# A change to a kernel

A Trainium2 kernel in raw Bass. Each change is traced through the code before it is run; then its result is given, and at the end why.

## The inputs

From the reference program:

~~~python
D_MODEL = 1024
BATCH = 1
SEQ = 256
DEPTH = 2
RET_HEADS = 4
RET_DK = 64
RET_DV = 128
RET_CHUNK = 128
RET_THETA = 10000.0
DSA_HEADS = 8
DSA_KV_HEADS = 2
DSA_DH = 64
DSA_ROT = DSA_DH // 4
ROPE_THETA = 500000.0
IDX_HEADS = 4
IDX_DH = 64
IDX_ROT = IDX_DH // 4
TOPK_MAX = 256
Q_BLOCK = 128
GLA_HEADS = 4
GLA_DK = 64
GLA_DV = 128
GLA_RANK = 16
GLA_TAU = 16.0
GLA_CHUNK = 64
N_BRANCH = 3
RMS_EPS = 1e-6
RET_W = RET_HEADS * RET_DV
DSA_W = DSA_HEADS * DSA_DH
GLA_W = GLA_HEADS * GLA_DV
IN_WIDTH = sum(w for _, w in IN_SPLITS)
CTX_LEN = 256
GRID_W = 64
ROPE_BASE = 10000.0
NORM_EPS = 1e-6
NEG_INF = -1e30
A_HEADS = 8
A_KV_HEADS = 2
A_HEAD_DIM = 64
A_WIDTH = A_HEADS * A_HEAD_DIM
A_KV_WIDTH = A_KV_HEADS * A_HEAD_DIM
WINDOW = 128
A_BLOCK = 128
B_GROUPS = 8
B_WIDTH = D_MODEL // 2
B_GROUP_DIM = B_WIDTH // B_GROUPS
CHUNK = 128
EVEN_MIX = A_WIDTH + B_WIDTH
EVEN_IN = A_WIDTH + 2 * A_KV_WIDTH + 2 * B_WIDTH + EVEN_MIX
C_HEADS = 16
C_NOPE = 64
C_ROPE = 32
C_V = 64
def setup_inputs(seed=0):
    out = dict(first_inputs(seed))
    for name, value in second_inputs(seed + 1).items():
        if name != "x":
            out[name + "_2"] = value
    return out
def setup_inputs(seed=0):
    import zlib
    import numpy as np
    out = dict(_drawn_inputs(seed))
    spreads = {}
    factors = {'pre_norm': 5.281,
     'post_norm': 8.0,
     'gla_w_lr': 8.0,
     'gla_b_lr': 8.0,
     'w_br_dsa': 3.219,
     'ctx_2': 3.865,
     'norm_g_2': 4.465,
     'b_ada_2': 4.242,
     'sink0_2': 8.0,
     'gm_ln_g_2': 8.0,
     'gm_ln_b_2': 8.0,
     'gm_bs_2': 8.0,
     'q_norm_2': 8.0,
     'w_qb_2': 2.836,
     'kv_norm_2': 8.0}
    for name, (base, spread) in spreads.items():
        noise = np.random.default_rng([zlib.crc32(name.encode()), seed]).standard_normal(out[name].shape)
        drawn = base * np.exp(spread * noise) if base else spread * noise
        out[name] = __import__('jax').numpy.asarray(drawn.astype(out[name].dtype))
    for name, factor in factors.items():
        out[name] = (out[name] * factor).astype(out[name].dtype)
    return out
~~~

## The kernel

This version passes the check below. Parts that the changes do not touch are left out, as marked.

~~~python
from contextlib import ExitStack
import numpy as np
import concourse.bass as bass
from concourse import mybir
from concourse.alu_op_type import AluOpType as ALU
F32 = mybir.dt.float32
F32R = mybir.dt.float32r
I32 = mybir.dt.int32
U8 = mybir.dt.uint8
ACT = mybir.ActivationFunctionType
AX = mybir.AxisListType.X
P = 128
D = 1024
KD = D // P
S = 256
TT = S // P
# ... lines 17 to 22 left out
RING = 3
SLOT = 4096
# ... lines 25 to 33 left out
MERGES = 6
# ... lines 35 to 42 left out
SLOT1 = {_n: _s for _n, _, _s in RING1}
# ... lines 44 to 66 left out
E_WIDE = ("e_g0", "e_g1", "e_o0", "e_o1")
# ... lines 68 to 102 left out
    def __init__(self, units, before=None):
# ... lines 104 to 228 left out
def build(nc, x, weights, cols, k1, gmask, ident_in, wlr, context, k2, gate_in, out):
    ctx = ExitStack()
    with ctx:
# ... lines 232 to 240 left out
        ring_low = first_of("ring_low", [P, RING, SLOT], F32R)
        ring = sb("ring", [P, RING, SLOT])
        X = first_of("X", [P, TT + CT, D])
        sb("x_rows", [P, TT, D])
        xhi1 = sb("xhi1", [P, KD, S], F32R)
# ... lines 246 to 268 left out
        xlo1 = sb1("xlo1", [P, KD, S], F32R)
        merge_high = first_of("merge_high", [P, KD, 512], F32R)
# ... lines 271 to 294 left out
        out_high = first_of("out_high", [P, 2, KD, 512], F32R)
# ... lines 296 to 314 left out
        glaT = dsaqkv[:].rearrange("p t c -> p (t c)")[:, 0:1024].rearrange("p (k s) -> p k s", k=4)
# ... lines 316 to 377 left out
        ova = sbo("ova", [P, NT, D])
# ... lines 379 to 381 left out
        y_hi, y_lo = xhi1, hT2_low[:, :, S:2 * S]
# ... lines 383 to 408 left out
        def event(name):
            if name not in E_:
                E_[name] = sem(name)
            return E_[name]
        pro = Units([(f"{s}ada{m}", (2, 3, 0, 1)[m]) for m in range(SHIFTS) for s in ("s_", "")])
        lay1 = []
        for l in range(DEPTH):
            lay1.append(Units(units_of_layer1(l), lay1[-1] if lay1 else pro))
        le = Units(units_of_layer_e(), lay1[-1])
# ... lines 418 to 421 left out
        PLAIN = [(l, m) for l in range(DEPTH) for m in range(MERGES) if not summed_on_pe(l, m)]
# ... lines 423 to 425 left out
        def chunk2(name):
            return [n for n, _, _ in CH2].index(name)
        SLOT2 = {name: (BASE2 + at) % RING for name, _, at in CH2}
        BEFORE1 = [sum(m % RING == p for m in range(SHIFTS)) for p in range(RING)]
        PER1 = [sum(p == q for q in SLOT1.values()) for p in range(RING)]
        BEFORE2 = [BEFORE1[p] + DEPTH * PER1[p] for p in range(RING)]
        def arrived1(eng, name, l):
            p = SLOT1[name]
            at = [n for n, _ in CH1].index(name)
            eng.wait_ge(slot_full[p], 16 * (BEFORE1[p] + l * PER1[p] + sum(SLOT1[n] == p for n, _ in CH1[:at + 1])))
        def previous1(name):
            at = [n for n, _ in CH1].index(name)
            return [n for n, _ in CH1[:at] if SLOT1[n] == SLOT1[name]][-1:]
        def landed_count(name):
            return BEFORE2[SLOT2[name]] + sum(SLOT2[n] == SLOT2[name] for n, _, _ in CH2[:chunk2(name) + 1])
        def arrived2(eng, name):
            eng.wait_ge(slot_full[SLOT2[name]], 16 * landed_count(name))
        def previous(name):
            return [n for n, _, _ in CH2[:chunk2(name)] if SLOT2[n] == SLOT2[name]][-1:]
# ... lines 445 to 447 left out
        def step_heads(g):
            t, heads = E_UNITS[2 * g]
            return t, slice(heads[0], E_UNITS[2 * g + 1][1][-1] + 1)
        def e_which(name):
            return 2 if name[3] == "g" else 3
        def out_piece(h, i):
# ... lines 454 to 459 stand in the diff
        def piece1(q):
            name, i, _ = PIECES1[q]
            return name, i, ring[:, SLOT1[name], i * PIECE:(i + 1) * PIECE]
        def merge_piece(m, i):
            slot = SLOT1[f"merge{m}"]
            c = slice(i * 1024, (i + 1) * 1024)
            return ring[:, slot, c], merge_high[:, 2 * i:2 * i + 2, :].rearrange("p k c -> p (k c)"), ring_low[:, slot, c]
        def merge_count(l, m, i):
            return 4 * (sum(MERGES - f for f in SPLIT_FROM[:l]) + m - SPLIT_FROM[l]) + i + 1
        def next_half(l, g):
            n = g - 5
            m, t = n // 2, n % 2
            return (m, t) if SPLIT_FROM[l] <= m < MERGES and n >= 0 else None
        def piece1_used(eng, q, l):
            if q + 1 in ENDS1:
                name, i, _ = PIECES1[q]
                filled(eng, lay1[l], ("gq", "gk")[i // 4] if name == "gla_qk" else f"{name}1")
            else:
                eng.wait_ge(event("piece1_used"), l * INNER1 + (q + 1 - sum(e <= q for e in ENDS1)))
        def piece(q):
            name, i = E_SPLIT[q // SPLIT_PIECES], q % SPLIT_PIECES
            c = slice(i * 1024, (i + 1) * 1024)
            return name, i, ring[:, SLOT2[name], c], ring_low[:, SLOT2[name], c]
        def wide_piece(j, i):
            c = slice(i * 1024, (i + 1) * 1024)
            slot = SLOT2[E_WIDE[j]]
            if E_WIDE[j] == "e_g1" and i < 2:
                return ring[:, slot, c], whi[:, i, :], ring_low[:, slot, c]
            buf = wide_late if j == len(E_WIDE) - 1 else wide
            return (ring[:, slot, c], buf[:, 2 * i:2 * i + 2, :].rearrange("p k c -> p (k c)"), ring_low[:, slot, c])
        def last_piece(q):
            h, i = q // 4, q % 4
            slot = SLOT2[f"o_o{h}"]
            c = slice(i * 1024, (i + 1) * 1024)
            if h == 0:
                whole = ring_low[:, SLOT2["adah5"], c]
            else:
                whole = wide[:, 4 + 2 * i:6 + 2 * i, :].rearrange("p k c -> p (k c)") if i < 2 else evv_high[:, i - 2, :]
            return ring[:, slot, c], whole, ring_low[:, slot, c]
# ... lines 499 to 516 left out
        def filled(eng, u, name):
            b, n = u.count(name)
            eng.wait_ge(bank_full[b], n + 1)
            return bank[b]
        def emptied(eng, u, name):
            b, n = u.count(name)
            eng.wait_ge(bank_free[b], n + 2)
# ... lines 524 to 529 left out
        def _(sp):
            def load(n, slot, width):
                sp.dma_start(ring[:, slot, 0:width], weights[n][:, 0:width]).then_inc(slot_full[slot], 16)
            sp.dma_start(col[:], cols).then_inc(event("col_in"), 16)
            for c in range(RING):
                load(c, c, CH0[c][1])
                if c == 1:
                    sp.dma_start(X[:, 0:TT, :], x.rearrange("(t p) d -> p t d", p=P)).then_inc(event("x_in"), 16)
            for c in range(RING, len(CH0)):
                filled(sp, pro, f"s_ada{c - RING}")
                load(c, c % RING, CH0[c][1])
            for l in range(DEPTH):
                for c, (name, width) in enumerate(CH1):
                    if c < RING and l == 0:
                        filled(sp, pro, f"s_ada{len(CH0) - RING + c}")
                    elif c < RING:
                        filled(sp, lay1[l - 1], ("out00", "out10", "out11")[c])
                    for old in previous1(name):
                        if old in SPLIT1:
                            sp.wait_ge(event("lo1_ready"), l * len(PIECES1) + SPLIT1[old])
                        elif old.startswith("ada") and not summed_on_pe(l, int(old[3])):
                            sp.wait_ge(event("ada_sum"), sum_number(l, int(old[3])))
                        else:
                            filled(sp, lay1[l], last1(old))
                    slot = SLOT1[name]
                    sp.dma_start(ring[:, slot, 0:width],
                                 weights[l * len(CH1) + (len(CH0) + c)][:, 0:width]).then_inc(slot_full[slot], 16)
                    if name == "merge5":
                        filled(sp, lay1[l], "do1")
                        sp.dma_start(gate_bias, gate_in[2 * l]).then_inc(event("gate_in"), 16)
                        sp.dma_start(post_row, gate_in[2 * l + 1]).then_inc(event("gate_in"), 16)
            last2 = {name: (le, "gs3" if name == "e_ws" else "s_" + name if name[0] == "a" else
                            f"eout{NT - 1}{name[3]}" if name[2] == "o" else
                            f"{name}{NT - 1}" if name[2] == "g" else f"{name}{E_ORDER[-1]}") for name, _, _ in CHE}
            last2.update({n: (lo, unit) for n, unit in (("o_kv", f"o_kv{NT - 1}"), ("o_q", "o_q1"), ("o_kvb", f"ov{NT - 1}1"),
                                                        ("o_qb", "oqb12"), ("o_g0", "o_g01"), ("o_g1", "o_g11"))})
            filled(sp, lay1[-1], "br111")
            sp.dma_start(X[:, TT:NT, :], context.rearrange("(t p) d -> p t d", p=P)).then_inc(event("ctx_in"), 16)
            for c, (name, width, _) in enumerate(CH2):
                if c < RING:
                    filled(sp, lay1[-1], ("out00", "out10", "out11")[c])
                for old in previous(name):
                    if old.startswith("adah"):
                        sp.wait_ge(event("ada_sum"), SUMS1 + int(old[4]) - 3)
                    else:
                        filled(sp, last2[old][0], last2[old][1])
                load(BASE2 + c, SLOT2[name], width)
                if name == "o_q":
                    filled(sp, le, f"eout{NT - 1}0")
                    sp.dma_start(gate_bias2, gate_in[2 * DEPTH]).then_inc(event("gate_in"), 16)
                if c == RING - 1:
                    sp.wait_ge(event("x_ready"), (DEPTH + 1) * TT)
                    sp.dma_start(kk[:], k2[:, 0:N_K2]).then_inc(event("kk_in"), 16)
            sp.wait_ge(event("x2_ready"), NT)
            sp.dma_start(fing, k2[:, N_K2:N_K2 + D]).then_inc(event("fing_in"), 16)
            for t in range(TT):
                sp.wait_ge(event("out_left"), t + 1)
                sp.dma_start(out[0, t * P:(t + 1) * P, 0:512], Y2[:, t, 0:512]).then_inc(stored, 16)
            sp.wait_ge(stored, 16 * 2 * TT)
# ... lines 589 to 591 left out
        def _(pe):
# ... lines 593 to 598 left out
            def ada_rows(u, name, slot):
                ps = begin(u, "s_" + name)
                for k in range(KD):
                    g = k % 4
                    mm = pe.matmul(ps[GROUP * g:GROUP * (g + 1), :], cst[:, k, :], ring[:, slot, k * 512:(k + 1) * 512],
# ... lines 604 to 616 left out
            def ada1(l, m):
                if summed_on_pe(l, m):
                    ada(lay1[l], f"ada{m}", msum[m % 2])
                else:
                    ada_summed(lay1[l], f"ada{m}", msum[m % 2], sum_number(l, m))
# ... lines 622 to 629 left out
            def project(u, name, slot, t, width):
                ps = begin(u, name)
                for k in range(KD):
                    mm = pe.matmul(ps[:, 0:width], hT[:, k, t * P:(t + 1) * P],
                                   ring[:, slot, k * width:(k + 1) * width],
                                   start=(k == 0), stop=(k == KD - 1))
                done(u, name, mm)
            def project_split(name, l, part=None):
                for q, (n, i, width) in enumerate(PIECES1):
                    if n != name or (part is not None and part != i // (KD // 2)):
                        continue
                    if i == 0:
                        for t in range(TT):
                            begin(lay1[l], f"{name}{t}")
                    pe.wait_ge(event("lo1_ready"), l * len(PIECES1) + (q + 1))
                    rows = PIECE // width
                    for t in range(TT):
                        o = bank[lay1[l].at[f"{name}{t}"][0]]
                        for j in range(rows):
                            k = i * rows + j
                            hi, low = xhi1[:, k, t * P:(t + 1) * P], xlo1[:, k, t * P:(t + 1) * P]
                            at = slice(j * width, (j + 1) * width)
# ... lines 652 to 701 left out
            for l in range(DEPTH):
# ... lines 703 to 706 left out
                slot = landed("idx")
# ... lines 708 to 852 left out
                def merge_half(m, t):
                    for i in (2 * t, 2 * t + 1):
                        pe.wait_ge(event("merge_low"), merge_count(l, m, i))
                        for r in range(TT):
                            o = begin(u, f"merge{m}{r}") if i == 0 else bank[u.at[f"merge{m}{r}"][0]]
                            for k in (2 * i, 2 * i + 1):
                                hi, low = xhi1[:, k, r * P:(r + 1) * P], xlo1[:, k, r * P:(r + 1) * P]
                                whole, rest = merge_high[:, k, :], ring_low[:, SLOT1[f"merge{m}"], k * 512:(k + 1) * 512]
                                for n, (a, b) in enumerate(((hi, whole), (hi, rest), (low, whole))):
                                    mm = pe.matmul(o[:, :], a, b, start=(k == 0 and n == 0), stop=(k == KD - 1 and n == 2))
                            if i == 3:
                                done(u, f"merge{m}{r}", mm)
                    if t == 0:
                        mm.then_inc(event("merge_half"), 1)
                def gap(g):
# ... lines 868 to 886 left out
                    if g == 12:
                        turn_branch("glaT", glag, "gla_ready")
# ... lines 889 to 891 left out
                for name in ("ret_g", "dsa_g", "gla_g") + tuple(f"merge{m}" for m in range(MERGES)):
                    split = name[0:5] == "merge" and int(name[5]) >= SPLIT_FROM[l]
                    slot = None if name in SPLIT1 or split else landed(name)
                    for t in range(TT):
                        if name in SPLIT1:
                            project_split(name, l, t)
                        elif split:
                            merge_half(int(name[5]), t)
                        else:
                            project(u, f"{name}{t}", slot, t, 512)
                        gap(g)
                        g += 1
                    if name.startswith("merge"):
                        m = int(name[5])
                        if summed_on_pe(l, m):
                            ada_rows(u, f"ada{m}", landed(f"ada{m}"))
                        if 0 < m <= SHIFTS:
                            ada1(l, m - 1)
# ... lines 910 to 919 stand in the diff
                            done(u, f"br{b}{t}{h}", mm)
                for t in range(TT):
                    pe.wait_ge(event("y_ready"), l * TT + (t + 1))
                    for h in range(2):
                        ps = begin(u, f"yT{t}{h}")
# ... lines 925 to 930 left out
                for t in range(TT):
                    for h in range(2):
                        emptied(pe, u, f"yT{t}{h}")
                    for h in range(2):
                        ps = begin(u, f"out{t}{h}")
                        for k in range(KD):
                            if (t, h, k) == (1, 1, KD // 2):
                                if l + 1 < DEPTH:
                                    turn_x1(l + 1, 0)
                                else:
# ... lines 941 to 947 stand in the diff
                                mm = pe.matmul(ps[:, :], a, b, start=(k == 0 and m == 0), stop=(k == KD - 1 and m == 2))
                        done(u, f"out{t}{h}", mm)
            def landed2(name):
                arrived2(pe, name)
                return SLOT2[name]
            def project_wide(u, name, j, t):
                ps = begin(u, name)
                for k in range(KD):
                    if k % 2 == 0:
                        pe.wait_ge(event("wide_low"), 4 * j + k // 2 + 1)
                    hi, low = xhi[:, k, t * P:(t + 1) * P], xlo[:, k, t * P:(t + 1) * P]
                    at = slice((k % 2) * 512, (k % 2) * 512 + 512)
                    _, whole, rest = wide_piece(j, k // 2)
                    for n, (a, b) in enumerate(((hi, whole[:, at]), (hi, rest[:, at]), (low, whole[:, at]))):
                        mm = pe.matmul(ps[:, :], a, b, start=(k == 0 and n == 0), stop=(k == KD - 1 and n == 2))
                done(u, name, mm)
            def gates_e(j):
                ps = begin(le, f"e_g0{j}")
                for k in range(KD):
# ... lines 967 to 969 left out
                    whole, rest = wide[:, k, j * P:(j + 1) * P], ring_low[:, SLOT2["e_g0"], at:at + P]
                    for n, (a, b) in enumerate(((whole, xhi), (rest, xhi), (whole, xlo))):
                        mm = pe.matmul(ps[:, :], a, b[:, k, :], start=(k == 0 and n == 0), stop=(k == KD - 1 and n == 2))
                done(le, f"e_g0{j}", mm)
            def project2(u, name, slot, t, width):
                ps = begin(u, name)
                for k in range(KD):
                    mm = pe.matmul(ps[:, 0:width], hT2[:, k, t * P:(t + 1) * P],
                                   ring[:, slot, k * width:(k + 1) * width], start=(k == 0), stop=(k == KD - 1))
# ... lines 979 to 989 left out
            slot = landed2("e_kv")
            for i, t in enumerate(E_ORDER):
# ... lines 992 to 994 left out
                project2(u, f"e_kv{t}", slot, t, 256)
            for q in range(len(E_SPLIT) * SPLIT_PIECES):
# ... lines 997 to 1002 left out
                for n, t in enumerate(E_ORDER):
# ... lines 1004 to 1008 left out
                    for k in range(2 * i, 2 * i + 2):
                        at = slice((k % 2) * 512, (k % 2) * 512 + 512)
                        hi, lo_ = xhi[:, k, t * P:(t + 1) * P], xlo[:, k, t * P:(t + 1) * P]
                        whole, rest = whi[:, q % 2, at], piece(q)[3][:, at]
                        for m, (a, b) in enumerate(((hi, whole), (hi, rest), (lo_, whole))):
# ... lines 1014 to 1075 left out
            for g in range(E_STEPS):
# ... lines 1077 to 1104 left out
                if g in E_SPATIAL:
                    slot = landed2("e_ws")
# ... lines 1107 to 1137 left out
            def gates_turned(n):
                slot = landed2(f"o_g{n}")
# ... lines 1140 to 1155 left out
            slot = landed2("o_kvb")
# ... lines 1157 to 1169 left out
            slot = landed2("o_qb")
# ... lines 1171 to 1207 left out
            def project_last(t, i, first, last):
# ... lines 1209 to 1211 left out
                for k in range(first, last):
# ... lines 1213 to 1216 left out
                    _, whole, rest = last_piece(4 * h + k // 2)
                    hi, low = y_hi[:, k, t * P:(t + 1) * P], y_lo[:, k, t * P:(t + 1) * P]
# ... lines 1219 to 1240 left out
        def _(act):
# ... lines 1242 to 1265 left out
            def scale_x1(l, t):
# ... lines 1267 to 1273 left out
                ins.then_inc(free(lay1[l], f"xT{t}0"), 1)
# ... lines 1275 to 1294 left out
            for l in range(DEPTH):
# ... lines 1296 to 1311 left out
                def high(first, last):
                    for q in range(first, last):
# ... lines 1314 to 1318 left out
                        act.activation(whi1[:, q % BUFFERS, :], w, ACT.Copy).then_inc(event("hi1_ready"), 1)
                for t in range(TT):
# ... lines 1321 to 1323 left out
                    act.activation(xhi1[:, :, c], hT[:, :, c], ACT.Copy).then_inc(event("xhi1_ready"), 1)
# ... lines 1325 to 1397 left out
                def merge_halves_high(g):
# ... lines 1399 to 1401 left out
                    if t == 0:
                        arrived1(act, f"merge{m}", l)
                    if m == SPLIT_FROM[l]:
                        filled(act, u, "gla_g1")
                    elif t == 0:
                        act.wait_ge(event("merge_half"), (merge_count(l, m - 1, 0) - 1) // 4 + 1)
                    else:
                        filled(act, u, f"merge{m - 1}1")
                    for i in (2 * t, 2 * t + 1):
                        w, whole, _ = merge_piece(m, i)
                        act.activation(whole, w, ACT.Copy).then_inc(event("merge_high"), 1)
# ... lines 1413 to 1416 left out
                for name in ("ret_g", "dsa_g", "gla_g") + tuple(f"merge{m}" for m in range(MERGES)):
                    for t in range(TT):
                        merge_halves_high(g)
                        if name[0] == "m":
# ... lines 1421 to 1423 left out
                            for r in ((t,) if m < SPLIT_FROM[l] else (0, 1) if t else ()):
                                copy_out(u, f"{name}{r}", G[:, r, m * 512:(m + 1) * 512], func=ACT.Copy if m < 3 else ACT.Sigmoid)
# ... lines 1426 to 1450 left out
                        if g == 12:
                            branch_out("glaT", glaT)
                            for r in range(TT):
                                emptied(act, u, f"merge2{r}")
                                act.activation(G[:, r, 0:1536], G[:, r, 0:1536], ACT.Sigmoid).then_inc(event("g_sig"), 1)
                        if g == 13:
                            branch_out("dsaT", dsaT)
                        g += 1
# ... lines 1459 to 1474 stand in the diff
                        settle()
                        if 2 * t + h:
                            act.wait_ge(event("o_ssq"), (l * TT + t) * 2 + h)
                        act.activation(o_sq, ps[:, :], ACT.Square, accum_out=st[:, 72 + 2 * t + h:73 + 2 * t + h]).then_inc(event("o_ssq"), 1)
                    act.wait_ge(event("o_part"), l * TT + (t + 1))
                    act.wait_ge(event("o_ssq"), (l * TT + t) * 2 + 2)
                    act.activation(st[:, 78 + t:79 + t], st[:, 73 + 2 * t:74 + 2 * t], ACT.Sqrt, scale=1.0 / D,
# ... lines 1482 to 1485 left out
                    elif t == 0:
# ... lines 1487 to 1490 left out
            def copy_rows(u, name, dst, ps, func=ACT.Copy, **more):
                act.activation(dst, ps, func, **more).then_inc(free(u, name), 1)
            u = le
            def rows_high(t):
                emptied(act, u, f"xT{t}0")
                emptied(act, u, f"xT{t}1")
                act.activation(xhi[:, :, t * P:(t + 1) * P], hT2[:, :, t * P:(t + 1) * P], ACT.Copy).then_inc(event("xhi_ready"), 1)
# ... lines 1498 to 1502 left out
            def split_high(q):
                name, i, w, _ = piece(q)
# ... lines 1505 to 1508 left out
                act.activation(whi[:, q % 2, :], w, ACT.Copy).then_inc(event("hi_ready"), 1)
            def wide_high(j, i):
# ... lines 1511 to 1517 left out
                w, whole, _ = wide_piece(j, i)
                act.activation(whole, w, ACT.Copy).then_inc(event("wide_high"), 1)
            def mixed_high(t):
                ps = filled(act, u, f"eyT{t}")
                act.activation(xhi[:, 4:KD, t * P:(t + 1) * P], ps[:, :].rearrange("p (k c) -> p k c", k=4),
                               ACT.Copy).then_inc(event("yhi_ready"), 1)
            def attended_high(t):
                emptied(act, u, f"eo{t}")
                c = slice(t * P, (t + 1) * P)
                act.activation(xhi[:, 0:4, c], egT[:, :, c], ACT.Copy).then_inc(event("ea_high"), 1)
# ... lines 1528 to 1534 left out
            for t in E_ORDER:
                ps = filled(act, u, f"e_kv{t}")
                step(act.activation(eqk[:, t, 512:640], ps[:, 0:P], ACT.Copy))
# ... lines 1538 to 1667 left out
            def last_high(q):
# ... lines 1669 to 1672 left out
                w, whole, _ = last_piece(q)
                act.activation(whole, w, ACT.Copy).then_inc(event("last_high"), 1)
            def values_high(j):
                emptied(act, u, f"mo{j}")
                act.activation(y_hi[:, j, :], hT2[:, j, 0:S], ACT.Copy).then_inc(event("oy_high"), 1)
# ... lines 1678 to 1694 left out
            for t in range(TT):
# ... lines 1696 to 1702 left out
                act.activation(st2[:, 8 + t:9 + t], st2[:, n - 1:n], ACT.Sqrt, scale=1.0 / D,
# ... lines 1704 to 1706 left out
                act.activation(Y2[:, t, 512:1024], Y2[:, t, 512:1024], ACT.Copy,
# ... lines 1708 to 1711 left out
        def _(pool):
# ... lines 1713 to 1718 left out
            whole = ti[:, 0, :].rearrange("p (t c) -> p t c", t=TT)
# ... lines 1720 to 1725 left out
            for dst, quarter in ((sinT, 0.0), (cosT, 0.25)):
# ... lines 1727 to 1732 left out
                for n, part in enumerate(TWO_PI):
                    if n > 0:
                        settle()
                    step(pool.tensor_scalar(whole, turn[:], part, None, ALU.mult))
                    settle()
                    step(pool.tensor_tensor(dst[:], ang[:] if n == 0 else dst[:], whole, ALU.subtract))
# ... lines 1739 to 1745 left out
            for l in range(DEPTH):
                u = lay1[l]
                def rotate(v, half, f0, heads):
# ... lines 1749 to 1755 left out
                    step(pool.tensor_tensor(x1, T[0], T[1], ALU.subtract))
# ... lines 1757 to 1772 left out
                emptied(pool, u, "gk")
                for i in range(1, len(LEVELS)):
                    pool.wait_ge(event("gexp"), l * 8 + i)
                    if i >= 3:
# ... lines 1777 to 1782 stand in the diff
                settle()
                step(pool.tensor_tensor(y1, T[0], T[1], ALU.subtract))
                step(pool.tensor_tensor(y2, T[2], T[3], ALU.add))
            u = le
# ... lines 1787 to 1831 left out
        def _(dve):
# ... lines 1833 to 1851 left out
            def mod_sum(slot, rows, v, bias=None):
                for k in range(KD):
                    w = ring[:, slot, k * 512:(k + 1) * 512]
                    if k == 0 and bias is None:
                        step(dve.tensor_scalar(rows, w, cst[:, k, v:v + 1], None, ALU.mult))
                    elif k == 0:
# ... lines 1858 to 1875 left out
            def norm_x1(l, t):
                dve.wait_ge(event("x_ssq"), l * TT + (t + 1))
                dve.tensor_scalar(st[:, 2 + t:3 + t], st[:, t:t + 1], 1.0 / D, EPS, ALU.mult, ALU.add).then_inc(event("x_var"), 1)
# ... lines 1879 to 1888 left out
            def scale_x1(l, t):
# ... lines 1890 to 1895 left out
                ins.then_inc(free(lay1[l], f"xT{t}1"), 1)
# ... lines 1897 to 1904 left out
            def norm_x2(n, order, parts, part):
                first, last = parts[part]
                dve.wait_ge(event("h2_ssq"), NT * n + last)
# ... lines 1908 to 1925 left out
            for l in range(DEPTH):
# ... lines 1927 to 1938 left out
                def low(first, last):
                    for q in range(first, last):
                        dve.wait_ge(event("hi1_ready"), l * len(PIECES1) + (q + 1))
                        dve.tensor_tensor(wlo1[:, q % BUFFERS, :], piece1(q)[2], whi1[:, q % BUFFERS, :],
                                          ALU.subtract).then_inc(event("lo1_ready"), 1)
                for t in range(TT):
                    dve.wait_ge(event("xhi1_ready"), l * TT + (t + 1))
                    c = slice(t * P, (t + 1) * P)
                    dve.tensor_tensor(xlo1[:, :, c], hT[:, :, c], xhi1[:, :, c], ALU.subtract).then_inc(event("xlo1_ready"), 1)
# ... lines 1948 to 1966 left out
                def scores(t, pieces):
                    n = P * (t + 1)
                    first = 0 if t == 0 else P
# ... lines 1970 to 2054 left out
                def gla_take(i):
                    kind = LEVELS[i]
                    for r in range(2):
                        ps = filled(dve, u, f"g{i}_{r}")
                        if kind == "cross":
                            dve.tensor_copy(AT[:, r, 2], ps[:, 0:2 * P].rearrange("p (j c) -> p j c", j=2)).then_inc(free(u, f"g{i}_{r}"), 1)
# ... lines 2061 to 2069 left out
                        ins.then_inc(free(u, f"g{i}_{r}"), 1)
# ... lines 2071 to 2074 left out
                def chunk_sum(m):
                    if not summed_on_pe(l, m):
                        arrived1(dve, f"ada{m}", l)
# ... lines 2078 to 2080 left out
                        mod_sum(SLOT1[f"ada{m}"], msum[m % 2], conds(l, m)[0], bias)
# ... lines 2082 to 2103 left out
                for name in ("ret_g", "dsa_g", "gla_g") + tuple(f"merge{m}" for m in range(MERGES)):
                    for t in range(TT):
                        if name in SPLIT1:
                            low(48 + 4 * g, min(52 + 4 * g, len(PIECES1)))
                        if next_half(l, g):
                            m, half = next_half(l, g)
                            for i in (2 * half, 2 * half + 1):
                                w, whole, rest = merge_piece(m, i)
                                dve.wait_ge(event("merge_high"), merge_count(l, m, i))
                                dve.tensor_tensor(rest, w, whole, ALU.subtract).then_inc(event("merge_low"), 1)
                        if name[0:5] == "merge" and t == 0 and int(name[5]) > 0:
# ... lines 2115 to 2121 left out
                        for i in (g - 5, g - 4) if g in (5, 7, 9) else ():
                            tq, heads = DSA_UNITS[i]
                            n, nh = P * (tq + 1), len(heads)
                            first = 0 if tq == 0 else P
# ... lines 2126 to 2129 left out
                            dve.scalar_tensor_tensor(lv, ps[:, :].rearrange("p (h n) -> p h n", h=nh), 0.125,
                                                     sc[:, first:first + n].unsqueeze(1).broadcast_to([P, nh, n]),
# ... lines 2132 to 2146 left out
                            filled(dve, u, "do1")
                            dve.wait_ge(event("dexp"), l * 6 + 6)
                            step(dve.reciprocal(st[:, 80:96], sm[:].rearrange("p t h -> p (t h)")))
                            gated("do", st[:, 80:96], 8, dsag, "dsa_ready", 2)
                        g += 1
# ... lines 2152 to 2165 stand in the diff
                for b in range(3):
                    for t in range(TT):
                        for h in range(2):
                            name = f"br{b}{t}{h}"
                            ps = filled(dve, u, name)
                            gv = G[:, t, b * D + h * 512:b * D + h * 512 + 512]
# ... lines 2172 to 2175 left out
                            emptied(dve, u, name)
                            emptied(dve, u, f"br{b - 1}{t}{h}")
                            settle()
                            ins = dve.tensor_tensor(yv, yv, gv, ALU.add)
                            if b == 2 and h == 1:
# ... lines 2181 to 2188 stand in the diff
                        ps = filled(dve, u, f"yT{t}{h}")
# ... lines 2190 to 2200 stand in the diff
                        for i in range(2):
                            emptied(dve, u, f"gb{i}")
                        c = slice(h * 512, (h + 1) * 512)
                        dve.wait_ge(event("o_ssq"), (l * TT + t) * 2 + h + 1)
                        dve.tensor_tensor(Y[:, t, c], ps[:, :], gpb[:, c], ALU.mult).then_inc(free(u, f"out{t}{h}"), 1)
                        if h == 0:
                            dve.tensor_scalar(st[:, 76 + t:77 + t], st[:, 72 + 2 * t:73 + 2 * t], 1.0 / D, EPS,
# ... lines 2208 to 2223 left out
                    elif t == 0:
# ... lines 2225 to 2233 left out
            def add_half(u, name, t, h, v, tmp):
                ps = filled(dve, u, f"{name}{t}{h}")
                c = slice(h * 512, (h + 1) * 512)
# ... lines 2237 to 2243 left out
            def rows_low(i):
                dve.wait_ge(event("xhi_ready"), i + 1)
                c = slice(E_ORDER[i] * P, (E_ORDER[i] + 1) * P)
                dve.tensor_tensor(xlo[:, :, c], hT2[:, :, c], xhi[:, :, c], ALU.subtract).then_inc(event("xlo_ready"), 1)
            def split_low(q):
                _, _, w, rest = piece(q)
                dve.wait_ge(event("hi_ready"), q + 1)
                dve.tensor_tensor(rest, w, whi[:, q % 2, :], ALU.subtract).then_inc(event("lo_ready"), 1)
            def wide_low(j, i):
                dve.wait_ge(event("wide_high"), 4 * j + i + 1)
                w, whole, rest = wide_piece(j, i)
                dve.tensor_tensor(rest, w, whole, ALU.subtract).then_inc(event("wide_low"), 1)
# ... lines 2256 to 2271 left out
            for t in range(NT):
# ... lines 2273 to 2275 left out
                dve.tensor_scalar(evv[:, t, :], evv[:, t, :], st2[:, 12 + t:13 + t], None, ALU.subtract).then_inc(event("ln_c"), 1)
# ... lines 2277 to 2315 left out
            def attended_low(t):
                dve.wait_ge(event("ea_high"), t + 1)
                c = slice(t * P, (t + 1) * P)
                dve.tensor_tensor(xlo[:, 0:4, c], egT[:, :, c], xhi[:, 0:4, c], ALU.subtract).then_inc(event("ea_low"), 1)
# ... lines 2320 to 2330 left out
            def mixed_low(t):
# ... lines 2332 to 2334 left out
                dve.tensor_tensor(xlo[:, 4:KD, c], ps[:, :].rearrange("p (k c) -> p k c", k=4),
                                  xhi[:, 4:KD, c], ALU.subtract).then_inc(free(u, f"eyT{t}"), 1)
# ... lines 2337 to 2470 left out
            def last_low(q):
                w, whole, rest = last_piece(q)
                dve.wait_ge(event("last_high"), q + 1)
                dve.tensor_tensor(rest, w, whole, ALU.subtract).then_inc(event("last_low"), 1)
            def values_low(j):
                dve.wait_ge(event("oy_high"), j + 1)
                dve.tensor_tensor(y_lo[:, j, :], hT2[:, j, 0:S], y_hi[:, j, :], ALU.subtract).then_inc(event("oy_low"), 1)
# ... lines 2478 to 2492 left out
            for t in range(TT):
                for i, (at, width) in enumerate(O_PIECES[t]):
# ... lines 2495 to 2504 left out
                    if i == len(O_PIECES[t]) - 2:
# ... lines 2506 to 2511 left out
                        dve.tensor_scalar(st2[:, 5 + t:6 + t], ssq, 1.0 / D, EPS, ALU.mult, ALU.add).then_inc(event("f_part"), 1)
# ... lines 2513 to 2566 left out
    for name, width, _ in CH2:
# ... lines 2568 to 2647 left out
~~~

## The check

Each version is built for the chip and then run in the instruction-level simulator with its race detector on. The run must end, and the outputs must be finite and agree with the reference within bounds. A version can fail by a data race, a semaphore race, a deadlock, NaN or inf, wrong values, a read of memory that it has not written, or a refusal by the build. The simulator fills memory that was never written with NaN and refuses most reads of bytes that still belong to an earlier tile. The race detector takes semaphore waits and drains, with what follows from them, as order. Queue order serves between TensorE's matmuls and transposes, except in the row-tile case below; on another engine it does not order a compute instruction's write after an earlier compute instruction's read, whatever the distance. It also counts as data races, when nothing orders them, two engines on one PSUM bank and 32-partition quadrant, reads included; two matmuls from different row tiles of one tiling mode into one bank and quadrant; and two Pool instructions in which different Q7 cores both read or both write the same 16 partitions, the cores being counted from each operand's start partition. A wait on an engine's compute instruction covers its earlier compute instructions. Most reads of SBUF or PSUM bytes last written under another tensor's name are refused, padding included.

## Change 1, to the kernel above

~~~diff
--- before.py
+++ after.py
@@ -454,6 +454,11 @@
             slot = SLOT1[f"out{h}"]
             c = slice(i * 1024, (i + 1) * 1024)
             return (ring[:, slot, c], out_high[:, h, 2 * i:2 * i + 2, :].rearrange("p k c -> p (k c)"), ring_low[:, slot, c])
+        def branch_piece(i):
+            slot = SLOT1["br2"]
+            c = slice(i * D, (i + 1) * D)
+            return ring[:, slot, c], merge_high[:, 2 * i:2 * i + 2, :].rearrange("p k c -> p (k c)"), ring_low[:, slot, c]
+        glaT_high, glaT_low = xhi1[:, 0:4, :], xlo1[:, 0:4, :]
         SPLIT1 = {name: q + 1 for q, (name, _, _) in enumerate(PIECES1)}
         ENDS1 = sorted([*SPLIT1.values(), SPLIT1["gla_qk"] - 4])
         INNER1 = len(PIECES1) - len(ENDS1)
@@ -910,10 +915,20 @@
                 for b, name in enumerate(("retT", "dsaT", "glaT")):
                     slot = landed(f"br{b}")
                     for t in range(TT):
-                        emptied(pe, u, f"{name}{t}")
+                        if b == 2:
+                            pe.wait_ge(event("gla_low"), l + 1)
+                        else:
+                            emptied(pe, u, f"{name}{t}")
                         for h in range(2):
                             ps = begin(u, f"br{b}{t}{h}")
-                            for k in range(4):
+                            for k in range(4) if b == 2 else ():
+                                pe.wait_ge(event("br_low"), 4 * l + k + 1)
+                                _, whole, rest = branch_piece(k)
+                                hi, low = glaT_high[:, k, t * P:(t + 1) * P], glaT_low[:, k, t * P:(t + 1) * P]
+                                c = slice(h * 512, (h + 1) * 512)
+                                for m, (a, w) in enumerate(((hi, whole), (hi, rest), (low, whole))):
+                                    mm = pe.matmul(ps[:, :], a, w[:, c], start=(k == 0 and m == 0), stop=(k == 3 and m == 2))
+                            for k in range(4) if b < 2 else ():
                                 mm = pe.matmul(ps[:, :], branchT[b][:, k, t * P:(t + 1) * P],
                                                ring[:, slot, k * D + h * 512:k * D + h * 512 + 512],
                                                start=(k == 0), stop=(k == 3))
@@ -941,7 +956,10 @@
                                     turn_x2(le, 1, E_ORDER[0])
                                     turn_x2(le, 2, E_ORDER[1])
                             if k % 2 == 0 and t == 0:
-                                pe.wait_ge(event("out_low"), 8 * l + 4 * h + k // 2 + 1)
+                                if h == 1 and k >= 4:
+                                    pe.wait_ge(event("out_low_far"), 2 * l + k // 2 - 1)
+                                else:
+                                    pe.wait_ge(event("out_low"), 6 * l + 4 * h + k // 2 + 1)
                             hi, low = y_high[:, k, t * P:(t + 1) * P], xlo1[:, k, t * P:(t + 1) * P]
                             whole, rest = out_high[:, h, k, :], ring_low[:, slots[h], k * 512:(k + 1) * 512]
                             for m, (a, b) in enumerate(((hi, whole), (hi, rest), (low, whole))):
@@ -1459,16 +1477,29 @@
                     if name.startswith("merge") and summed_on_pe(l, int(name[5])):
                         m = int(name[5])
                         ada_out(u, f"ada{m}", msum[m % 2], f"ada{m - 2}" if m > 1 else None)
-                for h in range(2):
-                    arrived1(act, f"out{h}", l)
-                    for i in range(4):
+                filled(act, u, f"merge{MERGES - 1}1")
+                for t in range(TT):
+                    emptied(act, u, f"glaT{t}")
+                act.activation(glaT_high, glaT, ACT.Copy).then_inc(event("gla_high"), 1)
+                arrived1(act, "br2", l)
+                for i in range(4):
+                    w, whole, _ = branch_piece(i)
+                    act.activation(whole, w, ACT.Copy).then_inc(event("br_high"), 1)
+                def out_high_of(h, first, last):
+                    if first == 0:
+                        arrived1(act, f"out{h}", l)
+                    for i in range(first, last):
                         w, whole, _ = out_piece(h, i)
                         act.activation(whole, w, ACT.Copy).then_inc(event("out_high"), 1)
+                out_high_of(0, 0, 4)
+                out_high_of(1, 0, 2)
                 for t in range(TT):
                     for h in range(2):
                         ps = filled(act, u, f"yT{t}{h}")
                         act.activation(y_high[:, 4 * h:4 * h + 4, t * P:(t + 1) * P], ps[:, :].rearrange("p (k c) -> p k c", k=4),
                                        ACT.Copy).then_inc(event("y_high_ready"), 1)
+                    if t == 0:
+                        out_high_of(1, 2, 4)
                 for t in range(TT):
                     for h in range(2):
                         ps = filled(act, u, f"out{t}{h}")
@@ -1777,6 +1808,10 @@
                         for r in range(2):
                             filled(pool, u, f"g{i - 2}_{r}")
                     pool.tensor_tensor(KL[:, i % 2], gkT[:], E[i % 2], ALU.mult).then_inc(event("gkl"), 1)
+                for i in range(2, 4):
+                    w, whole, rest = out_piece(1, i)
+                    pool.wait_ge(event("out_high"), 8 * l + 4 + i + 1)
+                    pool.tensor_tensor(rest, w, whole, ALU.subtract).then_inc(event("out_low_far"), 1)
             def rotate2(x1, x2, y1, y2, c, s, T):
                 for q, (a, b) in enumerate(((x1, c), (x2, s), (x2, c), (x1, s))):
                     step(pool.tensor_tensor(T[q], a, b, ALU.mult))
@@ -2152,14 +2187,19 @@
                     if name.startswith("merge"):
                         m = int(name[5])
                         if m == MERGES - 1:
+                            dve.wait_ge(event("gla_high"), l + 1)
+                            dve.tensor_tensor(glaT_low, glaT, glaT_high, ALU.subtract).then_inc(event("gla_low"), 1)
                             chunk_sum(m)
                         if 0 < m <= SHIFTS:
                             mod_out(u, f"ada{m - 1}", m - 1, l + 1, conds(l, m - 1))
-                def out_rest(h):
-                    for i in range(4):
-                        w, whole, rest = out_piece(h, i)
-                        dve.wait_ge(event("out_high"), 8 * l + 4 * h + i + 1)
-                        dve.tensor_tensor(rest, w, whole, ALU.subtract).then_inc(event("out_low"), 1)
+                def out_rest(h, i):
+                    w, whole, rest = out_piece(h, i)
+                    dve.wait_ge(event("out_high"), 8 * l + 4 * h + i + 1)
+                    dve.tensor_tensor(rest, w, whole, ALU.subtract).then_inc(event("out_low"), 1)
+                def branch_rest(i):
+                    w, whole, rest = branch_piece(i)
+                    dve.wait_ge(event("br_high"), 4 * l + i + 1)
+                    dve.tensor_tensor(rest, w, whole, ALU.subtract).then_inc(event("br_low"), 1)
                 dve.wait_ge(event("g_sig"), l * 2 + 2)
                 emptied(dve, u, f"merge{MERGES - 1}0")
                 emptied(dve, u, f"merge{MERGES - 1}1")
@@ -2181,8 +2221,13 @@
                                 ins.then_inc(event("y_ready"), 1)
                             else:
                                 step(ins)
-                    if b == 1:
-                        out_rest(0)
+                            if (b, t, h) == (1, 0, 1):
+                                branch_rest(0)
+                            elif (b, t, h) == (1, 1, 0):
+                                for i in range(1, 4):
+                                    branch_rest(i)
+                            elif b == 2 and 2 * t + h < 3:
+                                out_rest(0, 2 * t + h)
                 for t in range(TT):
                     for h in range(2):
                         dve.wait_ge(event("y_high_ready"), (l * TT + t) * 2 + h + 1)
@@ -2190,11 +2235,14 @@
                         c = slice(t * P, (t + 1) * P)
                         dve.tensor_tensor(xlo1[:, 4 * h:4 * h + 4, c], ps[:, :].rearrange("p (k c) -> p k c", k=4),
                                           y_high[:, 4 * h:4 * h + 4, c], ALU.subtract).then_inc(free(u, f"yT{t}{h}"), 1)
+                    if t == 0:
+                        out_rest(0, 3)
                     for h in range(2) if t == 0 else ():
                         ps = filled(dve, u, f"gb{h}")
                         c = slice(h * 512, (h + 1) * 512)
                         dve.tensor_tensor(gpb[:, c], ps[:, :], post_row[:, c], ALU.mult).then_inc(free(u, f"gb{h}"), 1)
-                out_rest(1)
+                for i in range(2):
+                    out_rest(1, i)
                 for t in range(TT):
                     for h in range(2):
                         ps = filled(dve, u, f"out{t}{h}")
~~~

### Trace

1. Hunks in order.
   - Names: `branch_piece(i)` gives ring slot `br2`, `merge_high[:, 2i:2i+2, :]` and `ring_low` slot `br2`. `glaT_high, glaT_low = xhi1[:, 0:4, :], xlo1[:, 0:4, :]`.
   - PE branches: b=2 waits `gla_low` and `br_low`, with three products per k from the split operands.
   - PE out: the wait becomes `out_low` (6 per layer) or `out_low_far` (2 per layer).
   - ACT: waits `merge51` filled and `glaT{t}` emptied, writes `glaT_high`, then four `br_high`, and out pieces in three groups.
   - Pool: rest of out piece h=1, i=2,3, incrementing `out_low_far`.
   - DVE: writes `glaT_low`; `out_rest(h, i)` and `branch_rest(i)` work per piece.
   - DVE branch loop: `branch_rest` at (1,0,1) and (1,1,0), `out_rest(0, 0..2)` during b=2.
   - DVE after yT: `out_rest(0, 3)` after t=0, `out_rest(1, 0..1)` after the turns.

2. Shapes of the new operands. `branch_piece(3)` covers ring elements 3072 to 4095 and `merge_high[:, 6:8, :]`, 2×512 = 1024 elements. The matmul's `w[:, c]` is 512 wide, one bank. `glaT` is 1024 elements viewed as k=4 by 256, equal to `xhi1[:, 0:4, :]`. Pool touches only ring, `out_high` and `ring_low`, all used as SBUF operands elsewhere. Shapes close.

3. Does `out_low` count correctly? DVE increments per layer: pieces (0,0), (0,1), (0,2), (0,3), (1,0), (1,1), which is six. PE at l=1, h=0, k=0 waits 6+0+0+1 = 7; at h=1, k=2 it waits 6+4+1+1 = 12, the sixth of layer 1. Far pieces: k=4 gives 2l+1, k=6 gives 2l+2, matching Pool's two increments. The (1,0) piece cannot overtake (0,3), as DVE issues (0,3) earlier and its queue is FIFO. Counts close.

4. Does `out_high` count correctly for Pool and DVE? ACT writes h=0 i=0..3, h=1 i=0,1, then h=1 i=2,3 after the t=0 `yT` copies. The per-layer numbers are 1..4, 5, 6, 7, 8. Pool waits `8 * l + 4 + i + 1`, 7 and 8 for i=2,3 at l=0. DVE waits 8l+4h+i+1. Both match.

5. Could the new waits form a cycle? PE's b=2 needs `br_low` 1..4. DVE issues piece 0 after processing `br101` and pieces 1..3 after `br110`, both b=1 units that PE issues before b=2. `br_high` comes from ACT after `merge51`, also earlier. `out_rest(0, 0..2)` needs `out_high` 1..3, issued by ACT with no wait on b=2. `out_rest(0, 3)` likewise. ACT's `out_high_of(1, 2, 4)` follows `yT0h`, which needs `y_ready` for t=0 and stands behind b=2 in PE's queue. The printed lines show no cycle; the bank table of the units is left out.

6. Reuse of `merge_high` and of ring slot `br2`. ACT waits `filled(act, u, f"merge{MERGES - 1}1")`, so PE's last merge reads of `merge_high` and `xhi1` are done. `rest = ring_low[...]` and `w = ring[...]` are subtracted in the same slot and columns; DVE waits `br_high` first, so ACT has read `w`. The refill of the slots waits `out00`, `out10` or `out11`, all after PE's b=2. No suspicion remains there on the printed lines.

7. Reuse of `xlo1`. DVE writes `glaT_low` after `gla_high`, which ACT raises only after `merge51`. Later DVE writes y's low parts into `xlo1` after `filled(dve, u, f"yT{t}{h}")`; the PE queue puts `yT` after all of b=2, and the Trainium skill states that matmuls complete in program order. This closes.

8. Reuse of `xhi1`, whose life now runs through b=2. Which other writer owns those bytes? The allocation reads
   `X = first_of("X", [P, TT + CT, D])`, `sb("x_rows", [P, TT, D])`, `xhi1 = sb("xhi1", [P, KD, S], F32R)`.
   The body of `first_of` is left out, but its use is visible. `ring_low = first_of(...)` precedes `ring = sb("ring", [P, RING, SLOT])` with the same shape, and `x_rows` is bound to no variable, so it only takes up space. That is a view laid over the allocations that follow.

9. Sizes under that layout: `x_rows` is 2×1024 = 2048 fp32 per partition, the bytes of `X[:, 0:TT, :]`. `xhi1` is 8×256 = 2048, starting at element 2048. With TT = 2, `X[:, TT:NT, :]` starts at 2048 and is the context half, the bytes of `xhi1`. `glaT_high` is the first 1024 of them, so `X` row block TT.

10. Who writes that half? SP, after both layers:
    `filled(sp, lay1[-1], "br111")` and then `sp.dma_start(X[:, TT:NT, :], context...)`.
    `br111` is b=1, t=1, h=1. In the kernel before the change that point is past the last printed reads of `xhi1`, the merges. The diff has no hunk on these lines.

11. After the change, PE finishes `br111` in layer 1 and goes on to b=2: `hi, low = glaT_high[:, k, t * P:(t + 1) * P], ...` for t=0,1, h=0,1, k=0..3, 12 matmuls per unit, 48 in all. SP is released by `br111`'s completion and issues the DMA at once. It waits for none of `br200`, `br201`, `br210`, `br211`.

12. Could another wait already hold SP past b=2? SP's earlier layer-1 waits concern loads of chunks that precede or include `out1`, and at `merge5` the `gate_in` loads, which wait for `do1`; PE must have b=2's bank and pieces independently of SP's context load. The next waits, `out00` and so on, come after this DMA. Could PE be ordered first instead? Its b=2 waits are `gla_low` and `br_low`, neither tied to the DMA. The DMA's write and PE's reads of `xhi1[:, 0:4, :]` therefore have no order, in either direction. In layer 0 there is no context load, so that layer is clean.

13. Consequence by timing: the Trainium skill gives about 2 µs fixed cost per DMA, while 48 matmuls of 512 columns take longer, so writes land while b=2 still reads. A read after landing would also be of bytes last written under `X`. The unordered pair exists on every schedule.

14. Weighing. Counts, shapes, the wait graph and the other reused buffers close. The context load into the bytes of `xhi1` is released by `br111`, one branch too early now that b=2 reads `glaT_high` there. The forecast is a data race between that DMA and the `br2` matmuls in layer 1; a refused read for foreign bytes is the second form of the same fault and ranks below it.

Verdict before the run: it fails with a data race (chance of passing: 4 in 100).

### Result

The version failed with a data race.

~~~text
RaceCondition: Single-core race (core 0)
WRITE(X) without proper synchronization with prior op READ(xhi1) which is PE instruction #2334, but this WRITE is only synchronized with PE instructions through #2332. The current op is SDMA packets on HWDGE queue of SP (qSPDynamicHW) engines 0,1,2,3,4,5,6,7,8,9,10,11,12,13,14,15 (#64 on engine 0).
Prior Instruction I-3191 :  PE Matmult out=[dt.float32@bank4_set:[[512, 128], [1, 512]]] in=[dt.float32r@ring_low_set+4096:[[12288, 128], [1, 512]], dt.float32r@xhi1_set:[[2048, 128], [1, 128]]] start_tensor_calc=False stop_tensor_calc=False tile_size=(128, 128) tile_position=(0, 0) 
Current Instruction I-174 :  SP DMACopy wait:S[bank_full3]>=40 out=[dt.float32@X_set+2048:[[4096, 128], [1024, 2], [1, 1024]]] in=[dt.float32@in_context_set:[[1024, 128], [131072, 2], [1, 1024]]] queue=qSPDynamicHW mode=Copy oob_is_err=True cce_op=AluOpType.bypass single_packet=False ant_dge_precooked=True  update:S[ctx_in]+=16
~~~

## Trying a fix

Steps 10 to 12 found it: `bank_full3` >= 40 is `br111`, covering PE #2332, while #2334 is the `hi, rest` matmul of `br200` at k=0, reading `xhi1` under SP's `X_set+2048` context load. SP must wait for `br211`, the last reader of `glaT_high`.

~~~diff
--- before.py
+++ after.py
@@ -569,5 +569,5 @@
             last2.update({n: (lo, unit) for n, unit in (("o_kv", f"o_kv{NT - 1}"), ("o_q", "o_q1"), ("o_kvb", f"ov{NT - 1}1"),
                                                         ("o_qb", "oqb12"), ("o_g0", "o_g01"), ("o_g1", "o_g11"))})
-            filled(sp, lay1[-1], "br111")
+            filled(sp, lay1[-1], "br211")
             sp.dma_start(X[:, TT:NT, :], context.rearrange("(t p) d -> p t d", p=P)).then_inc(event("ctx_in"), 16)
             for c, (name, width, _) in enumerate(CH2):
~~~

`br211` completes after all 48 split matmuls, and PE began them only after `gla_low`, so ACT's write and DVE's read of `glaT_high` are covered too. SP's next wait, `out00`, is later in PE order, so no cycle shows; `ctx_in` waits in left-out lines likely come in the out phase. The remaining risk is a second fault hidden behind this one, such as another tensor laid over `merge_high` or `xlo1`, or the error bounds. Chance of passing: 84 in 100.

The patched version passed the check.

The pass confirms that ordering the context load after `br211` removes the race; the patched version was not run on a chip. It cures the fault and gives up the overlap of the context load with the b=2 matmuls. Moving the load below the loop's `out00` wait would also order it, but later. That `ctx_in` waits come in the out phase was a guess at left-out lines; the pass excludes only a deadlock.

## Why change 1 failed

The check requires that waits or drains, or what follows from them, order a write after an earlier read by another engine; the wait for `br211` supplies that order, since PE matmuls complete in program order. Before the change the last printed PE reads of `xhi1` ahead of the context load were the merges, so `br111` protected them.

A chip would be exposed too: the Trainium skill's overview calls unsynchronized concurrent access to the same memory a real hazard, and context rows could replace `glaT_high` in layer 1 (not run).

The trace in hindsight. The forecast was right. Steps 10 to 12 decided it, and their finding holds. Step 10 is wrong in one clause: the merges are the last printed reads of `xhi1` only ahead of the context load, since `y_hi` is `xhi1` and `project_last` reads it later. The forecast does not rest on that clause. Step 8 read the overlay from `first_of`, whose body is left out; the race reported between `X` and `xhi1` confirms it. Step 12 also names only `gla_low` and `br_low` as PE's b=2 waits, although PE calls `landed(f"br{b}")` and `begin` there too; the wait for the landing of `br2` is on an earlier load, not on the context load, so the finding stands. Step 12 could not see `last1`, so whether the load of `out1` already held SP past b=2 was open; the message settles that it did not. Step 13's overlap in time, "writes land while b=2 still reads", is an estimate that no run measured; the race does not depend on it.

To carry over. When a change gives a buffer a later reader, find each tensor laid over the same bytes and check that its next write, even one by a DMA, is ordered after the new last read, by its own wait or through other waits.
